# A change to a kernel

A Trainium2 kernel in raw Bass. Each change is traced through the code before it is run; then its result is given, and at the end why.

## The inputs

From the reference program:

~~~python
D_MODEL = 1024
BATCH = 1
SEQ = 256
DEPTH = 2
MIX_WIDTH = D_MODEL
GM_HEADS = 4
GM_WIDTH = MIX_WIDTH // 2
GM_HEAD_DIM = GM_WIDTH // GM_HEADS
GM_CHUNK = 128
GLA_HEADS = 4
GLA_WIDTH = MIX_WIDTH - GM_WIDTH
GLA_DV = GLA_WIDTH // GLA_HEADS
GLA_KEY_WIDTH = GLA_WIDTH // 2
GLA_DK = GLA_KEY_WIDTH // GLA_HEADS
GLA_GATE_RANK = 16
GLA_TAU = 16.0
GLA_CHUNK = 64
IN_COLS = 2 * GM_WIDTH + 2 * GLA_KEY_WIDTH + 2 * GLA_WIDTH + GLA_GATE_RANK
D_FF = 2816
N_EXPERTS = 8
TOP_K = 2
D_FF_EXPERT = 3584
N_DENSE = (DEPTH + 1) // 2
N_MOE = DEPTH // 2
LN_EPS = 1e-5
RMS_EPS = 1e-6
DEEPNORM_ALPHA = (2 * DEPTH) ** 0.25
DEEPNORM_BETA = (8 * DEPTH) ** -0.25
GRID_W = 64
HEAD_DIM = 64
A_HEADS = 8
A_KV_HEADS = 2
B_HEADS = 8
B_KV_HEADS = 2
C_HEADS = D_MODEL // HEAD_DIM
Q_BLOCK = 128
WINDOW = 128
NA_KH = 8
NA_KW = 16
MEM_TOKENS = 256
MEM_HEADS = 4
MEM_HEAD_DIM = D_MODEL // MEM_HEADS
D_FF_2 = 256 * ((8 * D_MODEL // 3 + 255) // 256)
ROPE_THETA = 10000.0
N_ODD = DEPTH // 2
def setup_inputs(seed=0):
    out = dict(first_inputs(seed))
    for name, value in second_inputs(seed + 1).items():
        if name != "x":
            out[name + "_2"] = value
    return out
def setup_inputs(seed=0):
    import zlib
    import numpy as np
    out = dict(_drawn_inputs(seed))
    spreads = {}
    factors = {'gm_ln_b': 8.0,
     'gla_ba': 4.957,
     'ab_q_gain_2': 8.0,
     'ab_k_gain_2': 8.0,
     'ab_sink_2': 8.0,
     'c_rpb_2': 8.0}
    for name, (base, spread) in spreads.items():
        noise = np.random.default_rng([zlib.crc32(name.encode()), seed]).standard_normal(out[name].shape)
        drawn = base * np.exp(spread * noise) if base else spread * noise
        out[name] = __import__('jax').numpy.asarray(drawn.astype(out[name].dtype))
    for name, factor in factors.items():
        out[name] = (out[name] * factor).astype(out[name].dtype)
    return out
~~~

## The kernel

This version passes the check below. Parts that the changes do not touch are left out, as marked.

~~~python
import numpy as np
import concourse.bass as bass
from concourse import mybir
P = 128
F32 = mybir.dt.float32
F32R = mybir.dt.float32r
ALU = mybir.AluOpType
ACT = mybir.ActivationFunctionType
AX = mybir.AxisListType
T = 256
TT = T // P
D = 1024
KT = D // P
DEPTH = 2
LN_EPS, RMS_EPS = 1e-5, 1e-6
ALPHA = (2.0 * DEPTH) ** 0.25
GM_HEADS, GM_DIM = 4, 128
GM_W = GM_HEADS * GM_DIM
GLA_HEADS, GLA_DV, GLA_DK, GLA_RANK, GLA_CHUNK = 4, 128, 64, 16, 64
GLA_W, GLA_KW = GLA_HEADS * GLA_DV, GLA_HEADS * GLA_DK
GLA_TAU = 16.0
NCH = T // GLA_CHUNK
D_FF, D_FFE, N_EXP = 2816, 3584, 8
FC = 256
HD = 64
H2 = HD // 2
GRID_W, NA_KH, NA_KW = 64, 8, 16
ROWS = T // GRID_W
C_HEADS = D // HD
MEM_HEADS = 4
BIAS_ROWS = ROWS + 2
NEG = -1e30
WINDOW = 128
NH = 10
PAIR, FOUR = 64, 32
SLOTS = PAIR + FOUR
FE = 512
NQ = D_FFE // FE
RING = 9
MIX_RING = 6
SLOT = 2048
LINE = 128
APART = 64
NFF = D_FF // FC
AHEAD = 4
PAIRS = [(i, i + 1) for i in range(0, C_HEADS, 2)]
PROB = 6
CONST = {}
def build_constants():
    cols = []
    def add(name, a):
        a = np.asarray(a, np.float32).reshape(P, -1)
        start = sum(c.shape[1] for c in cols)
        CONST[name] = (start, a.shape[1])
        cols.append(a)
    eye = np.eye(P, dtype=np.float32)
    add("identity", eye)
    q = np.arange(T).reshape(TT, P).T[:, :, None]
    add("window", np.where(np.abs(q - np.arange(T)) <= WINDOW, 0.0, NEG) * HD ** 0.5)
    w = np.arange(P)[:, None] % GRID_W
    first = np.clip(w - NA_KW // 2, 0, GRID_W - NA_KW)
    k = np.arange(GRID_W)[None]
    add("neighbours", np.where((k >= first) & (k < first + NA_KW), 0.0, NEG)[:, ::-1] * HD ** 0.5)
    t = np.arange(T)
    def angles(pos, dim):
        inv = np.float32(10000.0) ** (-np.arange(0, dim, 2, dtype=np.float32) / np.float32(dim))
        return pos.astype(np.float32)[:, None] * inv[None].astype(np.float32)
    ang_2d = np.concatenate([angles(t // GRID_W, HD // 2), angles(t % GRID_W, HD // 2)], axis=-1)
    for name, ang in (("2d", ang_2d), ("1d", angles(t, HD))):
        for f, both in (("cos", (np.cos(ang), np.cos(ang))), ("sin", (-np.sin(ang), np.sin(ang)))):
            add(f"{f}_{name}", np.concatenate(both, axis=-1).reshape(TT, P, HD).transpose(1, 0, 2))
    add("scan_keep", np.tile((np.arange(2 * T) % GLA_CHUNK != 0).astype(np.float32), (P, 1)))
    add("slot_number", np.tile(np.arange(SLOTS), (P, 1)))
    e = np.arange(N_EXP)
    add("earlier_expert", np.tile((e[None, :] < e[:, None]).astype(np.float32).reshape(1, -1), (P, 1)))
    return np.concatenate(cols, axis=1)
CONST_ARRAY = build_constants()
class Steps:
    def __init__(self, nc, name, counted, by=1):
        self.sem = nc.alloc_semaphore(name)
        self.known = counted.get(name, {})
        self.made = {}
        self.value = 0
        self.by = by
    def step(self, *keys):
        self.value += self.by
        for key in keys:
            assert key not in self.made, key
            self.made[key] = self.value
        return self.sem, self.by
    def same(self, key, made):
        self.made[key] = self.made[made]
    def at(self, *key):
        if self.known:
            return self.sem, self.known[key]
        return self.sem, 1
class Queue:
    def __init__(self, eng):
        self.eng = eng
        self.passed = {}
    def wait_ge(self, sem, value):
        if self.passed.get(sem, 0) < value:
            self.passed[sem] = value
            self.eng.wait_ge(sem, value)
class Program:
    def __init__(self, nc, a, out, counted):
        self.nc, self.a, self.out = nc, a, out
        self.pe, self.act, self.dve = Queue(nc.tensor), Queue(nc.scalar), Queue(nc.vector)
        self.pool, self.sp = Queue(nc.gpsimd), Queue(nc.sync)
        self.all_steps = {}
        self.counted = counted
        self.t = self.steps("tensor_results")
        self.rounded = self.steps("weights_rounded")
        self.s = self.steps("scalar_results")
        self.split = self.steps("weights_split")
        self.v = self.steps("vector_results")
        self.g = self.steps("gpsimd_results")
        self.landed = self.landings("landed")
        self.x_landed = [self.steps(f"x_landed{tt}", 16) for tt in range(TT)]
        self.identity_landed = self.steps("identity_landed", 16)
        self.const_landed = self.steps("consts_landed", 16)
        self.rows_landed = self.steps("param_rows_landed", 16)
        self.small_landed = {st: self.steps(f"small_landed{st}", 16) for st in (0, 2, 3, 6, 9, 10)}
        self.norm_g_landed = self.steps("norm_gain_landed", 16)
        self.gain_landed = self.steps("gains_landed", 16)
        self.stored = self.steps("stores", 16)
        self.place_memory()
        self.plan_slots()
    def steps(self, name, by=1):
        self.all_steps[name] = made = Steps(self.nc, name, self.counted, by)
        return made
    def landings(self, name):
        return [[self.steps(f"slot{i}{part}_{name}", 16) for part in ("", "h")] for i in range(RING)]
    def place_memory(self):
        nc = self.nc
        base = (nc.sbuf_base + 31) // 32 * 32
        at = [base]
        def put(name, shape, dt=F32):
            words = int(np.prod(shape[1:]))
            offset = at[0]
            at[0] += (words * 4 + 31) // 32 * 32
            return nc.alloc_sbuf_tensor_at(name, shape, dt, offset=offset)
        def over(name, shape, dt, offset):
            return nc.alloc_sbuf_tensor_at(name, shape, dt, offset=offset)
        x_at = at[0] = (at[0] + LINE - 1) // LINE * LINE
        self.x_hi = put("x_hi", [P, KT, T], F32R)
        self.x_lo = put("x_lo", [P, KT, T], F32R)
        self.rows = put("x_rows", [P, TT, D])
        gain_at = at[0]
        self.gain = put("gain_bias", [P, 2, D])
        self.consts = put("consts", [P, CONST_ARRAY.shape[1]])
        self.params = put("param_rows", [P, P])
        self.cols = put("param_cols", [P, P])
        self.pickT = put("pickT", [P, TT, P], F32R)
        self.stats = put("stats", [P, TT, 2, 6])
        self.mv = put("mean_var", [P, TT, 2])
        self.rstd = put("rstd", [P, TT])
        self.minus_half = put("minus_half", [P, 32])
        small_at = at[0]
        self.small = put("small", [P, 512])
        self.place = put("slot_of_token", [P, 3, TT, N_EXP])
        self.chosen = put("chosen", [P, TT, N_EXP])
        self.overflow = put("overflow", [P, 1], mybir.dt.int32)
        self.biggest = put("largest_count", [P, 1])
        self.sink = put("sink", [P, 8])
        self.minus_sink = put("minus_sink", [P, 8])
        self.zero = put("zero", [P, 1])
        self.gains = put("gains", [P, 2, HD])
        self.gates = put("gates", [P, TT, N_EXP])
        self.spans = put("chunk_spans", [P, 2, 6])
        self.inv = put("inverse_norms", [P, 32])
        self.vstats = put("gating_stats", [P, TT, GM_HEADS, 8])
        self.att_stats = put("softmax_stats", [P, 16, 3, TT])
        self.raw, self.part_hi, self.part_lo, self.raw_hi = ([[], []] for _ in range(4))
        at[0] = (at[0] + LINE - 1) // LINE * LINE
        for i in range(RING):
            if i == MIX_RING:
                arena = at[0]
# ... lines 179 to 185 stand in the diff
                self.part_hi[turned].append(over(f"{name}part_hi{i}", [P, SLOT], F32R, at_place(hi_at)))
        at[0] = (at[0] + LINE - 1) // LINE * LINE
        silu_at = at[0]
        self.silu = [put(f"silu{i}", [P, FC]) for i in range(2)]
        self.h = [put(f"h{i}", [P, FC]) for i in range(2)]
        self.hT = over("hT", [P, 3, P], F32, at[0])
        self.hT_hi = [put(f"hT_hi{i}", [P, 2, P], F32R) for i in range(2)]
        self.hT_lo = [put(f"hT_lo{i}", [P, 2, P], F32R) for i in range(2)]
        y0_at = at[0]
        at[0] += 9216
        end = at[0]
        assert end <= nc.sbuf_usable_end, (end, nc.sbuf_usable_end)
        self.copied = over("copied_rows", [P, TT, D], F32, x_at)
        self.y = over("y", [SLOTS, D], F32, x_at + 4 * TT * D)
        self.y_hi = over("y_hi", [SLOTS, D], F32R, x_at + 4 * TT * D + 4 * D)
        self.y_lo = over("y_lo", [SLOTS, D], F32R, y0_at)
        self.xe = [over(f"expert_in{i}", [P, KT, SLOTS], F32, gain_at + i * 4 * KT * SLOTS) for i in range(2)]
        self.xe.append(over("expert_in2", [P, KT, SLOTS], F32, y0_at + 4 * D))
        self.gained = over("gained", [P, 2, 2, TT, HD], F32, small_at)
        self.picks = over("picks", [P, 2, TT * SLOTS], F32, small_at)
        self.router_raw = over("router_raw", [P, KT, N_EXP], F32, end - 3072)
        self.router_parts = over("router_parts", [P, KT, 2, N_EXP], F32R, end - 3072 + 4 * KT * N_EXP)
        self.logits = over("router_logits", [P, 512], F32, end - 3072 + 3 * 4 * KT * N_EXP)
        self.before_me = over("tokens_before", [P, 2, P], F32, silu_at)
        def overlay(items):
            o = arena
            made, offset = {}, {}
            for name, shape, dt, same_as in items:
                words = int(np.prod(shape[1:]))
                if same_as is None:
                    offset[name] = o
                    o += (words * 4 + 31) // 32 * 32
                else:
                    offset[name] = offset[same_as]
                made[name] = over(name, shape, dt, offset[name])
            assert o <= end, (o - arena, end - arena)
            return made, offset
        self.gla, _ = overlay([
            ("k_for_chunk", [P, NCH, 2, T], F32, None), ("scoresT", [P, TT, GLA_HEADS, T], F32, None),
            ("u", [P, TT, GM_W], F32, None), ("vg", [P, TT, GM_W], F32, None),
            ("v_gla", [P, TT, GLA_W], F32, None), ("silu_g", [P, TT, GLA_W], F32, None),
            ("q_heads", [P, 2, 2, T], F32, None), ("k_inv", [P, 2, T], F32, None),
            ("log_a", [P, 2, T], F32, None), ("tmp_a", [P, 2, T], F32, None),
            ("b_cum", [P, 2, T], F32, None), ("exp_b", [P, 2, T], F32, None),
            ("ws", [P, GM_HEADS, P], F32, None), ("wsT", [P, GM_HEADS, P], F32, None),
            ("gm_g", [P, GM_W], F32, None), ("gm_b", [P, GM_W], F32, None),
            ("a_raw", [P, KT, GLA_RANK], F32, None),
            ("a_hi", [P, KT, GLA_RANK], F32R, None), ("a_lo", [P, KT, GLA_RANK], F32R, None),
            ("wa2", [GLA_RANK, GLA_KW], F32, None),
            ("cat_hi", [P, KT, T], F32R, "k_for_chunk"), ("cat_lo", [P, KT, T], F32R, "scoresT"),
            ("norm_g", [P, GLA_W], F32, "ws"),
        ])
        self.qkv, at_qkv = overlay([
            ("qT", [P, KT, T], F32, None), ("kT", [P, KT, T], F32, None), ("v_att", [P, TT, D], F32, None),
            ("p0", [P, TT, T], F32, None), ("p1", [P, TT, T], F32, None),
            ("pT0", [P, TT, T], F32, None), ("pT1", [P, TT, T], F32, None),
            ("bias", [P, C_HEADS, BIAS_ROWS, GRID_W], F32, None), ("p2", [P, TT, T], F32, None),
            ("p3", [P, TT, T], F32, None), ("p4", [P, TT, T], F32, None), ("p5", [P, TT, T], F32, None),
            ("cat_hi", [P, KT, T], F32R, "qT"), ("cat_lo", [P, KT, T], F32R, "kT"),
        ])
        self.ab, _ = overlay([
            ("qT", [P, KT, T], F32, None), ("cat_lo", [P, KT, T], F32R, None), ("kT", [P, 4, T], F32, None),
            ("proj", [P, TT, 1536], F32, None),
            ("p0", [P, TT, T], F32, None), ("p1", [P, TT, T], F32, None), ("p2", [P, TT, T], F32, None),
            ("p3", [P, TT, T], F32, None), ("p4", [P, TT, T], F32, None), ("p5", [P, TT, T], F32, None),
            ("pT0", [P, TT, T], F32, None), ("pT1", [P, TT, T], F32, None),
            ("rot0", [P, TT, 12, HD], F32, None), ("rot1", [P, TT, 12, HD], F32, None), ("scratch", [P, 2, NH, HD], F32, None),
            ("cat_hi", [P, KT, T], F32R, "qT"),
        ])
        self.mem_row, self.mem_hi, self.mem_lo = (
            over(name, [P, *shape], dt, at_qkv["bias"] + i * D * TT * 4)
            for i, (name, shape, dt) in enumerate((("mem_row", (TT, D), F32), ("mem_hi", (KT, T), F32R), ("mem_lo", (KT, T), F32R))))
        self.bank = [nc.alloc_psum_tensor(f"bank{i}", [P, 512], F32) for i in range(8)]
    def prob(self, tensors):
        return [tensors[f"p{i}"] for i in range(PROB)]
    def pick(self, e, tt):
        return self.picks[:, (e - 1) % 2, tt * SLOTS:(tt + 1) * SLOTS]
    def const(self, name):
        start, n = CONST[name]
        return self.consts[:, start:start + n]
# ... lines 266 to 310 left out
    def plan_attention(self, st, blocks, turned, wo, last_head):
        n = 2 * len(blocks)
        self.ring.square_blocks(st, [(w, c, kh) for w, c in blocks for kh in range(2)]
                                + [(wo, c, kh) for kh in range(2) for c in (0, 512)], turned)
# ... lines 315 to 323 left out
class Ring:
    def __init__(self, p, landed, rounded, split):
        self.p, self.landed, self.rounded, self.split = p, landed, rounded, split
        self.names, self.load, self.frees = [], {}, []
        self.slot, self.before = {}, {}
        self.turned = {}
    def add(self, name, load, turned=False):
        self.names.append(name)
        self.load[name] = load
        self.turned[name] = int(turned)
    def square_blocks(self, st, blocks, turned=()):
        for n, (w, col, kh) in enumerate(blocks):
            src = w[kh * 512:(kh + 1) * 512, col:col + 512].rearrange("(k p) n -> p k n", p=P)
            self.add((st, n), [("whole", src)], n in turned)
# ... lines 338 to 425 left out
    def where(self, name):
# ... lines 427 to 430 left out
        return self.p.raw[self.turned[name]][i], self.landed[i][0]
# ... lines 432 to 449 left out
    def round(self, *names):
        p = self.p
        for name in self.whole(names):
            i, t = self.slot[name], self.turned[name]
            p.act.wait_ge(*self.landed[i][0].at(name, self.load[name][-1][0]))
            p.nc.scalar.activation(p.part_hi[t][i][:, :], p.raw[t][i][:, :], ACT.Copy).then_inc(*self.rounded.step((name,)))
    def subtract(self, *names):
        p = self.p
        for name in self.whole(names):
            i, t = self.slot[name], self.turned[name]
# ... lines 460 to 472 left out
    def ready(self, name):
        self.p.pe.wait_ge(*self.split.at(name))
        i, t = self.slot[name], self.turned[name]
# ... lines 476 to 958 left out
def pe_gather_two(p, group, part):
    pe, nc = p.pe, p.nc
    first, second = group
# ... lines 962 to 964 left out
    elif first >= 2:
        pe.wait_ge(*p.v.at("added", first - 2, 1, 1))
# ... lines 967 to 972 left out
    mm.then_inc(*p.t.step(("gathered", first, part)))
# ... lines 974 to 1331 left out
def act_mem(p, st):
# ... lines 1333 to 1351 left out
    turned = lambda h: act_turned_p(p, st, pT, h)
# ... lines 1353 to 1356 left out
    turned(0)
    soft(1)
    soft(2)
    turned(1)
# ... lines 1361 to 1363 left out
    turned(2)
# ... lines 1365 to 1367 left out
    turned(3)
# ... lines 1369 to 1387 left out
        nc.scalar.activation(x, x, ACT.Copy, scale=alpha).then_inc(*p.s.step(("total", n)))
# ... lines 1389 to 1734 left out
def dve_ab(p, st):
# ... lines 1736 to 1755 left out
    def rotate(kind, tt):
# ... lines 1757 to 1767 left out
        made.then_inc(*p.v.step(("turned", st, kind, tt)))
        dve.wait_ge(*p.v.at("turned", st, kind, tt))
# ... lines 1770 to 1830 left out
def dve_router(p, st):
# ... lines 1832 to 1837 left out
    first = sm[:, 32:48].rearrange("p (t e) -> p t e", t=TT)
# ... lines 1839 to 1859 left out
    for i in range(2):
        nc.vector.tensor_scalar(first, rank, float(i), None, ALU.is_equal).then_inc(*p.v.step(("is_rank", i)))
        dve.wait_ge(*p.v.at("is_rank", i))
        nc.vector.tensor_tensor(prod, first, logit, ALU.mult).then_inc(*p.v.step(("rank_logit", i)))
# ... lines 1864 to 1886 left out
    nc.vector.tensor_scalar(first, rank, 0.0, None, ALU.is_equal).then_inc(*p.v.step(("is_first",)))
    nc.vector.tensor_scalar(prod, rank, 1.0, None, ALU.is_equal).then_inc(*p.v.step(("is_second",)))
    for tt in range(TT):
        dve.wait_ge(*p.v.at("is_second"))
        nc.vector.tensor_scalar(first[:, tt, :], first[:, tt, :], top[:, tt:tt + 1], None, ALU.mult).then_inc(
            *p.v.step(("first_gate", tt)))
        dve.wait_ge(*p.v.at("first_gate", tt))
        made = nc.vector.scalar_tensor_tensor(out=p.gates[:, tt, :], in0=prod[:, tt, :], scalar=top[:, 2 + tt:3 + tt],
                                              in1=first[:, tt, :], op0=ALU.mult, op1=ALU.add)
    made.then_inc(*p.v.step(("gates",)))
def dve_pick(p, e, first):
# ... lines 1898 to 1900 left out
    for tt in range(TT):
        made = nc.vector.tensor_scalar(p.pick(e, tt), p.const("slot_number"),
                                       p.place[:, (first + e // N_EXP) % 3, tt, e % N_EXP:e % N_EXP + 1], None, ALU.is_equal)
    made.then_inc(*p.v.step(("pick", e)))
def dve_experts(p, st, count, first=0, following=None):
    dve, nc = p.dve, p.nc
    def add(e, halves=range(TT)):
        if e == 0 and first == 0:
# ... lines 1909 to 1937 left out
    for q in range(count * NQ):
# ... lines 1939 to 1960 left out
        for coming in gathered_in(e, count) if c == 2 else ():
            dve_pick(p, coming, first)
# ... lines 1963 to 2122 left out
        kind, which = p.stages[st][:2]
# ... lines 2124 to 2135 left out
        kind, which = p.stages[st][:2]
# ... lines 2137 to 2148 left out
        kind, which = p.stages[st][:2]
# ... lines 2150 to 2161 left out
        kind, which = p.stages[st][:2]
# ... lines 2163 to 2187 left out
def experts_again(p, st):
# ... lines 2189 to 2207 left out
    with nc.If(more > 0):
# ... lines 2209 to 2226 left out
        dve_experts(p, st, 2 * N_EXP, first=1)
# ... lines 2228 to 2247 left out
    before, behind = range(0, moe), range(moe + 1, len(p.stages))
# ... lines 2249 to 2336 left out
~~~

## The check

Each version is built for the chip and then run in the instruction-level simulator with its race detector on. The run must end, and the outputs must be finite and agree with the reference within bounds. A version can fail by a data race, a semaphore race, a deadlock, NaN or inf, wrong values, a read of memory that it has not written, or a refusal by the build. The simulator fills memory that was never written with NaN and refuses most reads of bytes that still belong to an earlier tile.

## Change 1, to the kernel above

~~~diff
--- before.py
+++ after.py
@@ -179,7 +179,7 @@
             raw_at, hi_at = at[0], at[0] + 4 * SLOT + APART
             at[0] = hi_at + 4 * SLOT + APART
             for name, turned in (("", 0), ("turned_", 1)):
-                at_place = lambda first: first + (x_at + turned * APART - first) % LINE
+                at_place = lambda first: first + (APART // 2 if turned else (x_at - first) % LINE)
                 self.raw[turned].append(over(f"{name}raw{i}", [P, SLOT], F32, at_place(raw_at)))
                 self.part_lo[turned].append(over(f"{name}part_lo{i}", [P, SLOT], F32R, at_place(raw_at)))
                 self.raw_hi[turned].append(over(f"{name}raw_hi{i}", [P, SLOT], F32, at_place(hi_at)))
~~~

### Trace

1. The diff has one hunk, in `place_memory`.
 - The `at_place` lambda changes from `first + (x_at + turned * APART - first) % LINE` to `first + (APART // 2 if turned else (x_at - first) % LINE)`.
 - It sets the byte offsets of `raw`, `part_lo`, `raw_hi` and `part_hi`, each in a plain and a `turned_` view, for slots 0 to 8. No semaphore, PSUM bank, shape or instruction changes.

2. Parsing and binding. The conditional sits inside the parentheses, so the lambda adds either 32 or a remainder. `turned` takes 0 and 1 from `("", 0), ("turned_", 1)`. Does late binding matter? The lambda is called in the same trip that creates it, in every `over(...)` of the loop, so each call sees its own `turned`. `APART // 2` is the integer 32. This closes.

3. Alignment of the bases. `x_at` is rounded up to `LINE`, so it is 0 mod 128. Before the loop `at[0] = (at[0] + LINE - 1) // LINE * LINE`, so slot 0 has `raw_at` at 0 mod 128. `hi_at = raw_at + 8192 + 64 = raw_at + 8256`, which is 64 mod 128. The slot ends at `hi_at + 8256`, i.e. `raw_at + 16512`, and 16512 = 129 × 128, so slots 1, 4 and 8 also start at 0 mod 128.

4. Plain views, old and new. For `raw` the remainder is (0 − 0) % 128 = 0; for `raw_hi` and `part_hi` it is (0 − 64) % 128 = 64. Both forms agree with `turned` 0. The plain bytes stay at `raw_at` to `raw_at + 8192` and at `hi_at + 64` to `hi_at + 8256`.

5. Turned views.
 - Old raw: (64 − 0) % 128 = 64, so bytes `raw_at + 64` to `raw_at + 8256`. Old hi: (64 − 64) % 128 = 0, so `hi_at` to `hi_at + 8192`.
 - New raw: `raw_at + 32` to `raw_at + 8224`. New hi: `hi_at + 32` to `hi_at + 8224`.

6. Can a turned view now spill into its neighbour? Raw ends at `raw_at + 8224`, below `hi_at = raw_at + 8256`. Hi ends at `hi_at + 8224`, below the next slot at `hi_at + 8256`. For slot 8, the last, the end lies 32 bytes below the `at[0]` from which `silu_at` is taken. Each half still has 8256 bytes for 8192 plus a shift of at most 64. No overlap between halves or slots arises.

7. Do raw and `part_lo` of one name still coincide, as the split may need? Both use `at_place(raw_at)`, so turned raw and turned `part_lo` start at the same byte; `raw_hi` and `part_hi` both use `at_place(hi_at)`. In `round`, `p.part_hi[t][i]` and `p.raw[t][i]` take the same `t` from `self.turned[name]`, and `where` returns `self.p.raw[self.turned[name]][i]`. Writer and reader therefore use the same view, with no mixture of offsets.

8. Could reuse of a slot by a plain name after a turned one become unordered? The turned and plain views of one half shared almost all bytes before (shift 64) and share them now (shift 32). Pairs of halves that were disjoint remain disjoint. The freeing waits are left out, but they work by name and slot, and no pair of views gains or loses an overlap.

9. The arena from `MIX_RING`, slot 6, overlaps the mixing buffers.
 - Turned raw of slot 6 now reaches arena bytes 32 to 63 as well, inside `k_for_chunk` (0 to 8192), already overlapped by the old view.
 - Turned hi now covers 8288 to 16480 against 8256 to 16448. The extra 32 bytes fall in `u`, which starts at 16384 and was already met to 16448; the plain view reaches 16512.
 - The same buffers meet the same slots. Which names get slots 6 to 8 is in left-out lines, but every new byte is one that the plain view of that half already uses.

10. Legality of the addresses. The Trainium skill (SBUF page) asks that an operand start at a multiple of its element size, 4 bytes for fp32. The new starts are 32 and 96 mod 128, so matmul, ScalarE, VectorE and DMA operands comply. They also remain multiples of 32, like every other `put`. The skill's 16-byte SBUF line is also respected; it concerns speed, and 128-byte placement is not stated as a correctness rule.

11. Space: `at[0] = hi_at + 4 * SLOT + APART` is unchanged, so `end` and its assert are unchanged, as are `silu_at` and `y0_at`.

12. Weighing. Only the position within the padding of each half moves, with no change in data, order or size. The riskiest new access is turned hi of slot 8, ending 32 bytes below the next region, closed by `at[0] = hi_at + 4 * SLOT + APART`. A pass is forecast; what remains is the left-out ring code relying on an exact offset.

Verdict before the run: it passes the check (chance of passing: 95 in 100).

### Result

The version passed the check. It also gave the right result on a Trainium2 chip.

## Why change 1 passed

A near version failed with a data race:

~~~text
RaceCondition: Single-core race (core 0)
WRITE(turned_part_hi5_122) without proper synchronization with prior op WRITE(k_for_chunk_169) which is Pool instruction #20, but this WRITE is only synchronized with Pool instructions through #6.
Prior Instruction I-3784 :  PL Memset out=[dt.float32@k_for_chunk_169_set:[[2048, 128], [1, 2048]]] mode=Const constant=0  update:S[gpsimd_results]++1
Current Instruction I-2782 : ACT Activation wait:S[slot5_landed]>=16 out=[dt.float32r@turned_part_hi5_122_set:[[2048, 128], [1, 2048]]] in=[dt.float32@turned_raw5_119_set:[[2048, 128], [1, 2048]], 0, 1, 0] func=ActivationFunctionType.Copy  update:S[weights_rounded]++1
~~~

From that version to this one:

~~~diff
--- before.py
+++ after.py
@@ -42,5 +42,4 @@
 LINE = 128
 APART = 64
-TURNED_AT = 32
 NFF = D_FF // FC
 AHEAD = 4
@@ -181,5 +180,5 @@
             at[0] = hi_at + 4 * SLOT + APART
             for name, turned in (("", 0), ("turned_", 1)):
-                at_place = lambda first: first + (x_at + turned * TURNED_AT - first) % LINE
+                at_place = lambda first: first + (APART // 2 if turned else (x_at - first) % LINE)
                 self.raw[turned].append(over(f"{name}raw{i}", [P, SLOT], F32, at_place(raw_at)))
                 self.part_lo[turned].append(over(f"{name}part_lo{i}", [P, SLOT], F32R, at_place(raw_at)))
~~~

The fragile place is the end of each turned `hi` view, because every half has only `APART` = 64 spare bytes. `hi_at` is `raw_at + 4 * SLOT + APART`, so it is 64 mod 128, and the slot ends at `hi_at + 8256`. The new term `APART // 2 if turned` adds 32 whatever the base, so turned `hi` ends at `hi_at + 8224`, 32 bytes inside. Turned `raw` ends at `raw_at + 8224`, below `hi_at`.

The near version aimed at a residue: `(x_at + turned * TURNED_AT - first) % LINE` with `TURNED_AT = 32`. For `raw` this gives 32, but for `hi` it gives (32 − 64) % 128 = 96. The view then ends at `hi_at + 8288`, 32 bytes past the slot. For slot 5 those bytes are the start of slot 6, where `arena` begins and `k_for_chunk` lies. The message names exactly that pair: the Pool Memset of `k_for_chunk` (I-3784) and the Activation writing `turned_part_hi5` (I-2782), synchronized with Pool only through #6, not #20.

The deciding rule comes from the code's arithmetic: shift plus 8192 must not exceed 8256, as the message shows that the Activation on slot 5 is not ordered after the Pool Memset of `k_for_chunk`.

The trace in hindsight. Steps 3, 5 and 6 decided it: the 64 mod 128 base of `hi_at`, the new end at `hi_at + 8224`, and the room of 8256 bytes. Recounted, 16512 is 129 × 128, so the same margin holds at every slot, slot 5 beside the arena included. Step 9's byte ranges, 8288 to 16480 against 8256 to 16448, also hold.

Steps 8 and 9 rested partly on left-out lines: the freeing waits and which names take slots 6 to 8. Step 12's open doubt, that unseen ring code relies on an exact offset, is settled for this version by the simulator pass and, separately, by the right result on the chip. No chip result is shown for the near version.

To carry over. When a change moves a view inside a padded slot, compute the shift for every base residue and compare shift plus length with the slot's room, above all at the slot bordering a region with other synchronization. A modulo that aims at a residue can yield a larger shift than the constant it names.
